# A change to a kernel

A Trainium2 kernel in Tile. Each change is traced through the code before it is run; then its result is given, and at the end why.

## The inputs

From the reference program:

~~~python
D_MODEL = 1024
BATCH = 1
SEQ = 2048
DEPTH = 1
DEC_BATCH = 8
DEC_SEQ = 8
PAST_LEN = 16384
PAGE_SIZE = 128
H_A = 8
DK_A = 128
DV_A = 128
QK_A = H_A * DK_A
D_A = H_A * DV_A
CHUNK = 64
D_B = 1024
CONV_W = 31
PLE_DIM = 256
EPS = 1e-6
SPLIT_SIZES = (QK_A, QK_A, D_A, D_A, D_B, D_B, D_B, D_MODEL, D_MODEL)
N_IN = sum(SPLIT_SIZES)
SPLIT_POINTS = tuple(int(v) for v in np.cumsum(SPLIT_SIZES)[:-1])
kernel_name = "hybrid_hgrn2_conformer_step"
_first_inputs = setup_inputs
_narrow_inputs = setup_inputs
~~~

The reference program's inputs, by name, type and shape:

~~~text
x_prompt: float32 [1, 2048, 1024]
x_sample: float32 [8, 8, 1024]
state_hgrn: float32 [1, 8, 8, 128, 128]
state_conv: float32 [1, 8, 30, 1024]
p_prompt: float32 [1, 1, 2048, 256]
p_sample: float32 [1, 8, 8, 256]
lb_param: float32 [1, 1024]
norm_mix: float32 [1, 1024]
w_in: float32 [1, 1024, 9216]
b_in: float32 [1, 9216]
gnorm_a: float32 [1, 1024]
w_br_a: float32 [1, 1024, 1024]
conv_w: float32 [1, 31, 1024]
conv_b: float32 [1, 1024]
ln_g: float32 [1, 1024]
ln_b: float32 [1, 1024]
w_br_b: float32 [1, 1024, 1024]
w_o: float32 [1, 1024, 1024]
w_ple: float32 [1, 256, 1024]
w_ple_gate: float32 [1, 1024, 1024]
norm_ple: float32 [1, 1024]
norm_final: float32 [1024]
~~~

## The kernel

This version passes the check below. Parts that the changes do not touch are left out, as marked.

~~~python
import bisect
from contextlib import ExitStack
import concourse.bass as bass
import concourse.tile as tile
from concourse import mybir
from concourse._compat import with_exitstack
from concourse.masks import make_identity
F32 = mybir.dt.float32
F32R = mybir.dt.float32r
I32 = mybir.dt.int32
AF = mybir.ActivationFunctionType
ALU = mybir.AluOpType
PSUM = bass.MemoryType.PSUM
DRAM = bass.MemoryType.DRAM
P = 128
KB = 8
D = 1024
NH = 8
SEQ = 2048
NS = 64
T = SEQ + NS
HALF = 1024
G = 512
CW = 31
EPS = 1e-6
TAP_RATIO = 2.2
UNIT_OF = {"q": 0, "f": 1, "v": 2, "za": 3, "ga": 4, "gb": 5, "zb": 6, "ma": 7, "mb": 8}
def view(t, off, dims):
    return bass.AP(t.tensor, t.offset + off, [list(t.ap[0])] + [list(d) for d in dims])
def f32(ap):
    return ap.bitcast(F32)
@with_exitstack
def tile_hybrid_step(
# ... lines 34 to 39 left out
):
    nc = tc.nc
    ctx.enter_context(tc.manual_schedule())
    x_s2 = x_sample.rearrange("b t d -> (b t) d")
    p_s2 = p_sample[0].rearrange("b t d -> (b t) d")
    y_s2 = y_s.rearrange("b t d -> (b t) d")
    dram = ctx.enter_context(tc.tile_pool(name="dram", bufs=1, space=DRAM))
    g_dr = dram.tile([D, T], F32, name="g_dr")
    cv_dr = dram.tile([D, T], F32, name="cv_dr")
    zb_dr = dram.tile([D, T], F32, name="zb_dr")
    ma_dr = dram.tile([D, T], F32, name="ma_dr")
    mb_dr = dram.tile([D, T], F32, name="mb_dr")
    am_dr = dram.tile([D, T], F32, name="am_dr")
    mgh_dr = dram.tile([D, T], F32, name="mgh_dr")
    mgl_dr = dram.tile([D, T], F32, name="mgl_dr")
    const = ctx.enter_context(tc.tile_pool(name="const", bufs=1))
    xres = ctx.enter_context(tc.tile_pool(name="xres", bufs=1))
    st12 = ExitStack()
    wp = st12.enter_context(tc.tile_pool(name="wp", bufs=3, side="right"))
    stg = st12.enter_context(tc.tile_pool(name="stg", bufs=5, side="right"))
    ps_mm = st12.enter_context(tc.tile_pool(name="ps_mm", bufs=3, space=PSUM))
    st1 = ExitStack()
    c1 = st1.enter_context(tc.tile_pool(name="c1", bufs=1))
    h2 = st1.enter_context(tc.tile_pool(name="h2", bufs=2))
    h1 = st1.enter_context(tc.tile_pool(name="h1", bufs=1))
    xp = st1.enter_context(tc.tile_pool(name="xp", bufs=3))
    sm = st1.enter_context(tc.tile_pool(name="sm", bufs=4))
    ps_1 = st1.enter_context(tc.tile_pool(name="ps_1", bufs=1, space=PSUM))
    ident = const.tile([P, P], F32, name="ident")
    make_identity(nc, ident)
    vrow = xp.tile([P, P], F32, tag="xt", name="vrow", bufs=4)
# ... lines 71 to 73 left out
    vcol = const.tile([P, P], F32, name="vcol")
    tr = ps_1.tile([P, G], F32, tag="tr", name="tr")
    nc.tensor.transpose(tr[:, 0:P], vrow, ident)
    nc.vector.tensor_copy(vcol, tr[:, 0:P])
    def bias(kind, j):
        c = UNIT_OF[kind] * 8 + j
        return vcol[:, c:c + 1]
    def vc(i, j):
        c = 72 + 8 * i + j
        return vcol[:, c:c + 1]
    NMIX, GNA, CB, LNG, LNB, NPLE, LBP = range(7)
    mhalf = const.tile([P, 1], F32, name="mhalf")
    nc.vector.memset(mhalf, -0.5)
    epst = const.tile([P, 1], F32, name="epst")
    nc.vector.memset(epst, EPS)
    onest = const.tile([P, P], F32, name="onest")
    nc.vector.memset(onest, 1.0 / D)
    lbv = c1.tile([P, NH], F32, name="lbv")
    oml = c1.tile([P, NH], F32, name="oml")
    lbt = vcol[:, 72 + 8 * LBP:80 + 8 * LBP]
    lmx = c1.tile([P, NH], F32, name="lmx")
# ... lines 95 to 102 left out
    cw_r = xp.tile([CW, D], F32, tag="xt", name="cw_r", bufs=4)
    nc.sync.dma_start(out=cw_r, in_=conv_w[0])
    cw = c1.tile([P, KB, 32], F32, name="cw")
    tr = ps_1.tile([P, G], F32, tag="tr", name="tr")
# ... lines 107 to 109 left out
    dmask = c1.tile([P, 32], F32, name="dmask")
# ... lines 111 to 113 left out
    for h in (1, 2, 4, 8, 16):
        nb = 16 // h
        red = c1.tile([P, 16], F32, name="red", tag="red", bufs=2)
# ... lines 117 to 119 left out
        m = c1.tile([P, 16], I32, name=f"lmask{h}")
        nc.vector.tensor_copy(
            m.rearrange("p (b i) -> p b i", i=h), red[:, 0:nb].unsqueeze(2).broadcast_to([P, nb, h]))
        lmask[h] = m
    smask = c1.tile([NS, 8], F32, name="smask")
    nc.vector.tensor_reduce(
        out=smask, in_=ident[0:NS, 0:NS].rearrange("p (b i) -> p b i", i=8), axis=mybir.AxisListType.X, op=ALU.add)
    lvl = [c1.tile([P, 2, 576], F32, name=f"lvl{i}") for i in range(3)]
    for t in lvl:
        nc.gpsimd.memset(t, 0.0)
    at = c1.tile([P, 4, P], F32, name="at")
    at_s = c1.tile([NS, NS], F32, name="at_s")
    qm = c1.tile([P, 8, NS], F32, name="qm")
    for t in (at, at_s, qm):
        nc.gpsimd.memset(t, 0.0)
    s_all = c1.tile([P, NH, P], F32, name="s_all")
    tails = c1.tile([P, NH, 30], F32, name="tails")
    nc.gpsimd.memset(tails, 0.0)
    d32p = ps_1.tile([P, 5, 96], F32, name="d32p")
    nc.vector.memset(d32p, 0.0)
    units = []
    clock = [0.0]
    class Unit:
        def __init__(self, n, block, xs, c0, evac, extra=0.0):
            self.n, self.block, self.xs, self.c0, self.evac = n, block, xs, c0, evac
            self.pre, self.post = [], []
            self.i = len(units)
            units.append(self)
            clock.append(clock[-1] + n / 512.0 + extra)
    blocks = []
    class Block:
        def __init__(self, src):
            self.src = src
            self.i = len(blocks)
            self.raw = self.hi = self.lo = None
            blocks.append(self)
    def load_raw(b):
        b.raw = wp.tile([P, KB, P], F32, tag="raw", name="raw", bufs=2)
        nc.sync.dma_start(out=b.raw, in_=b.src.rearrange("(k p) c -> p k c", p=P))
    def split_w(b):
        b.hi = wp.tile([P, KB, P], F32R, tag="whi", name="whi")
        b.lo = wp.tile([P, KB, P], F32R, tag="wlo", name="wlo")
        nc.scalar.activation(out=b.hi, in_=b.raw, func=AF.Copy)
        nc.vector.tensor_tensor(out=b.lo, in0=b.raw, in1=f32(b.hi), op=ALU.subtract)
        b.raw = None
    X = {}
    def x_alloc(slot, cap=None):
        cap = cap or (512, 576)[slot]
        X[slot] = (xres.tile([P, KB, cap], F32R, tag=f"x{slot}h", name=f"x{slot}h"),
                   xres.tile([P, KB, cap], F32R, tag=f"x{slot}l", name=f"x{slot}l"))
    xt = {}
    def x_load(b):
        n = P if b < 16 else NS
        t = xp.tile([P, D], F32, tag="xt", name="xt", bufs=4)
        xt[b] = t
        src = x_prompt[0, b * P:(b + 1) * P, :] if b < 16 else x_s2
        nc.sync.dma_start(out=t[0:n], in_=src)
    def x_norm(b):
        n = P if b < 16 else NS
        t = xt[b]
        ss = sm.tile([P, 2], F32, tag="xss", name="xss")
        for e in range(2):
            junk = h1.tile([P, G], F32, tag="kt", name="junk")
            nc.scalar.activation(out=junk[0:n], in_=t[0:n, e * G:(e + 1) * G], func=AF.Square, accum_out=ss[0:n, e:e + 1])
        rs = sm.tile([P, 1], F32, tag="xrs", name="xrs")
        nc.gpsimd.tensor_tensor(out=rs[0:n], in0=ss[0:n, 0:1], in1=ss[0:n, 1:2], op=ALU.add)
        nc.gpsimd.tensor_scalar(out=rs[0:n], in0=rs[0:n], scalar1=1.0 / D, scalar2=EPS, op0=ALU.mult, op1=ALU.add)
        nc.gpsimd.tensor_tensor(out=rs[0:n], in0=rs[0:n], in1=mhalf[0:n], op=ALU.pow)
        nc.vector.tensor_scalar(out=t[0:n], in0=t[0:n], scalar1=rs[0:n], scalar2=None, op0=ALU.mult)
    def x_transpose(slot, bs, pool_tags):
        xh, xl = X[slot]
        bs4 = [b for b in bs if b < 16]
        for k in range(KB):
            pool, tag = pool_tags[k % len(pool_tags)]
            pt = pool.tile([P, G], F32, tag=tag, name="xtr")
            n = P * len(bs4)
# ... lines 196 to 201 left out
    def x_transpose_sample(slot, pool_tags):
        xh, xl = X[slot]
        pool, tag = pool_tags[0]
        pt = pool.tile([P, G], F32, tag=tag, name="xtr")
        for k in range(KB):
            nc.tensor.transpose(pt[:, NS * k:NS * (k + 1)], xt[16][0:NS, P * k:P * (k + 1)], ident[0:NS, 0:NS])
        for k in range(KB):
            nc.scalar.activation(out=xh[:, k, 512:576], in_=pt[:, NS * k:NS * (k + 1)], func=AF.Copy, scale=vc(NMIX, k))
            nc.vector.scalar_tensor_tensor(
                out=xl[:, k, 512:576], in0=pt[:, NS * k:NS * (k + 1)], scalar=vc(NMIX, k),
                in1=f32(xh[:, k, 512:576]), op0=ALU.mult, op1=ALU.subtract)
    todo = []
    pend = []
    now = [0]
    def store(out, in_, lag=0):
        if lag:
            pend.append((now[0] + lag, out, in_))
        else:
            nc.scalar.dma_start(out=out, in_=in_)
    def flush(i):
        keep = [e for e in pend if e[0] > i]
        for e in pend:
            if e[0] <= i:
                nc.scalar.dma_start(out=e[1], in_=e[2])
        pend[:] = keep
    def at_time(t, fn, prio=2):
        todo.append((t, prio, len(todo), fn))
    s_state = {}
    class Hgrn:
        def __init__(self, j, tok0, smp):
            self.j, self.tok0, self.smp = j, tok0, smp
            self.n = 576 if smp else 512
            self.m = 5 if smp else 4
            self.kq = self.rp = self.v = self.za = None
        def alloc_kq(self):
            if self.kq is None:
                self.kq = h2.tile([P, 2, 576], F32, tag="kq", name="kq")
                self.rp = h2.tile([P, 2, 576], F32, tag="rp", name="rp")
                nc.gpsimd.memset(self.rp[:, 0, 0:self.n], 1.0)
        def evac_f(self, ps, o, n):
            self.alloc_kq()
            nc.scalar.activation(out=self.rp[:, 1, o:o + n], in_=ps[:, 0:n], func=AF.Sigmoid, bias=bias("f", self.j))
        def evac_q(self, ps, o, n):
            nc.scalar.activation(out=self.kq[:, 1, o:o + n], in_=ps[:, 0:n], func=AF.Silu, bias=bias("q", self.j))
        def evac_v(self, ps, o, n):
            if o == 0:
                self.vt = h1.tile([P, 576], F32, tag="vt", name="vt")
            nc.scalar.activation(out=self.vt[:, o:o + n], in_=ps[:, 0:n], func=AF.Identity, bias=bias("v", self.j))
        def evac_za(self, ps, o, n):
            if o == 0:
                self.za = h2.tile([P, 576], F32, tag="za", name="za")
            nc.scalar.activation(out=self.za[:, o:o + n], in_=ps[:, 0:n], func=AF.Silu, bias=bias("za", self.j))
        def v_turn(self):
            self.v = h2.tile([P, 4, P], F32, tag="v", name="v")
            pt = ps_1.tile([P, G], F32, tag="tr", name="vtr")
            for c in range(4):
                nc.tensor.transpose(pt[:, P * c:P * (c + 1)], self.vt[:, P * c:P * (c + 1)], ident)
            nc.scalar.activation(out=self.v, in_=pt.rearrange("p (c d) -> p c d", c=4), func=AF.Copy)
        def v_turn_sample(self):
            self.vs = h1.tile([NS, P], F32, tag="vs", name="vs")
            pt = ps_1.tile([P, G], F32, tag="tr", name="vtr")
            nc.tensor.transpose(pt[0:NS, 0:P], self.vt[:, 512:576], ident)
            nc.scalar.activation(out=self.vs, in_=pt[0:NS, 0:P], func=AF.Copy)
            self.s0 = xp.tile([P, 8, P], F32, tag="xt", name="s0", bufs=4)
            nc.sync.dma_start(out=self.s0, in_=state_hgrn[0, :, self.j].rearrange("b k v -> k b v"))
            self.vm = xp.tile([NS, 8, P], F32, tag="xt", name="vm", bufs=4)
            nc.gpsimd.tensor_tensor(
                out=self.vm, in0=self.vs.unsqueeze(1).broadcast_to([NS, 8, P]),
                in1=smask.unsqueeze(2).broadcast_to([NS, 8, P]), op=ALU.mult)
        def prep(self):
            n, j = self.n, self.j
            f = self.rp[:, 1, 0:n]
            nc.vector.tensor_scalar(
                out=f, in0=f, scalar1=oml[:, j:j + 1], scalar2=lbv[:, j:j + 1], op0=ALU.mult, op1=ALU.add)
            nc.scalar.activation(out=self.kq[:, 0, 0:n], in_=f, func=AF.Identity, scale=-1.0, bias=1.0)
            nc.vector.tensor_scalar(out=f, in0=f, scalar1=1e-30, scalar2=None, op0=ALU.max)
        def grow(self, h):
            n = self.n if h <= 4 else 512
            nb = n // (2 * h)
            io = view(self.rp, 0, [[576 + h, 2], [2 * h, nb], [1, h]])
            tt = view(self.rp, 576 + 2 * h - 1, [[-h, 2], [2 * h, nb], [0, h]])
            nc.vector.tensor_tensor(out=io, in0=io, in1=tt, op=ALU.mult)
        def decay(self, h):
            n = self.n if h <= 4 else 512
            nb = n // (2 * h)
            lv = lvl[h.bit_length() % 3]
            if h == 1:
                o, a, b = (view(t, 577, [[2, n // 2]]) for t in (lv, self.kq, self.rp))
            else:
                o, a, b = (view(t, 0, [[576 + h, 2], [2 * h, nb], [1, h]]) for t in (lv, self.kq, self.rp))
            nc.vector.tensor_tensor(out=o, in0=a, in1=b, op=ALU.mult)
        def chunks(self, h):
            for c in range(4):
                yield c, 4
            if self.smp and h <= 4:
                yield 4, 2
        def mm_diag(self):
            for c, nq in self.chunks(0):
                for b in range(nq):
                    o = P * c + 32 * b
                    nc.tensor.matmul(
                        d32p[32 * b:32 * b + 32, c, 0:32], lhsT=self.kq[:, 0, o:o + 32], rhs=self.kq[:, 1, o:o + 32],
                        start=True, stop=True)
        def mm_level(self, h):
            lv = lvl[h.bit_length() % 3]
            kk = self.kq if h == 1 else lv
            if h == 16:
                self.ab = ps_1.tile([P, 4, P], F32, tag="ab", name="ab")
# ... lines 310 to 325 left out
        def evac_diag(self):
            m = self.m
            self.d32 = h1.tile([P, 5, 32], F32, tag="d32", name="d32")
            nc.vector.tensor_tensor(
                out=self.d32[:, 0:m], in0=d32p[:, 0:m, 0:32], in1=dmask.unsqueeze(1).broadcast_to([P, m, 32]),
                op=ALU.mult)
        def evac_level(self, h):
            m = 4 if h > 4 else self.m
            nb = 16 // h
            src = (view(self.ab, 0, [[P, 4], [16, 1], [1, 16]]) if h == 16 else
                   view(d32p, 16 + 16 * h.bit_length(), [[96, m], [h, nb], [1, h]]))
            nc.vector.copy_predicated(
                view(self.d32, h, [[32, m], [2 * h, nb], [1, h]]),
                view(lmask[h], 0, [[0, m], [h, nb], [1, h]]),
                src)
# ... lines 341 to 353 left out
        def final(self):
            n = self.n
            nc.vector.tensor_tensor(
                out=self.kq[:, :, 0:n], in0=self.kq[:, :, 0:n], in1=self.rp[:, :, 0:n], op=ALU.mult)
            if self.smp:
                nc.vector.tensor_copy(
                    view(qm, 0, [[72, 8], [1, 8]]), self.kq[:, 1, 512:576].rearrange("p (b i) -> p b i", i=8))
        def k_turn(self):
            self.kt = h1.tile([P, 4, P], F32, tag="kt", name="kt")
            pt = ps_1.tile([P, G], F32, tag="tr", name="ktr")
            for c in range(4):
                nc.tensor.transpose(pt[:, P * c:P * (c + 1)], self.kq[:, 0, P * c:P * (c + 1)], ident)
            nc.scalar.activation(out=self.kt, in_=pt.rearrange("p (c d) -> p c d", c=4), func=AF.Copy)
        def k_turn_sample(self):
            self.kts = h1.tile([NS, P], F32, tag="kts", name="kts")
            pt = ps_1.tile([P, G], F32, tag="tr", name="ktr")
            nc.tensor.transpose(pt[0:NS, 0:P], self.kq[:, 0, 512:576], ident)
            nc.scalar.activation(out=self.kts, in_=pt[0:NS, 0:P], func=AF.Copy)
        def mm_kv(self):
            self.kv = ps_1.tile([P, 4, P], F32, tag="kv", name="kv")
            for c in range(4):
                nc.tensor.matmul(self.kv[:, c, :], lhsT=self.kt[:, c, :], rhs=self.v[:, c, :], start=True, stop=True)
        def chain(self):
            j = self.j
            prev = s_state.get(j)
            st = h2.tile([P, 4, P], F32, tag="st", name="st")
            self.s = [prev]
            for c in range(4):
                out = st[:, c, :]
                if c == 3 and self.tok0 == HALF - G:
                    out = s_all[:, j, :]
                if prev is None:
                    nc.vector.tensor_copy(out, self.kv[:, c, :])
                else:
# ... lines 388 to 393 left out
            if self.tok0 + G == SEQ:
                store(nh_p[0, 0, j], prev, 1)
        def mm_o(self):
            self.o = ps_1.tile([P, 4, P], F32, tag="o", name="o")
            for c in range(4):
                last = self.s[c] is None
                nc.tensor.matmul(self.o[:, c, :], lhsT=at[:, c, :], rhs=self.v[:, c, :], start=True, stop=last)
                if not last:
                    nc.tensor.matmul(
                        self.o[:, c, :], lhsT=self.kq[:, 1, P * c:P * (c + 1)], rhs=self.s[c], start=False, stop=True)
        def norm(self, o, n, m):
            ss = sm.tile([P, 4], F32, tag="oss", name="oss")
            on = h1.tile([P, 4, P], F32, tag="on", name="on")
            for c in range(m):
                nc.scalar.activation(out=on[0:n, c, :], in_=o[0:n, c, :], func=AF.Square, accum_out=ss[0:n, c:c + 1])
            rs = sm.tile([P, 4], F32, tag="ors", name="ors")
# ... lines 410 to 413 left out
            for c in range(m):
                nc.scalar.activation(out=on[0:n, c, :], in_=o[0:n, c, :], func=AF.Copy, scale=rs[0:n, c:c + 1])
            return on
        def norm_o(self):
            self.on = self.norm(self.o, P, 4)
        def turn_o(self):
            j, t0 = self.j, self.tok0
            pt = ps_1.tile([P, G], F32, tag="tr", name="otr")
            for c in range(4):
                nc.tensor.transpose(pt[:, P * c:P * (c + 1)], self.on[:, c, :], ident)
            g = stg.tile([P, 576], F32, tag="st", name="gst")
            nc.vector.scalar_tensor_tensor(
                out=g[:, 0:G], in0=pt, scalar=vc(GNA, j), in1=self.za[:, 0:G], op0=ALU.mult, op1=ALU.mult)
            store(g_dr[P * j:P * (j + 1), t0:t0 + G], g[:, 0:G], 1)
        def sample_o(self):
            self.os = ps_1.tile([P, 4, P], F32, tag="o", name="os")
            o = self.os[0:NS, 0, :]
            nc.tensor.matmul(o, lhsT=at_s, rhs=self.vs, start=True, stop=False)
            for b in range(8):
                nc.tensor.matmul(o, lhsT=qm[:, b, :], rhs=self.s0[:, b, :], start=False, stop=(b == 7))
        def sample_decay(self):
            dl = self.rp[:, 1, 512:576].rearrange("p (b i) -> p b i", i=8)[:, :, 7:8]
            nc.gpsimd.tensor_tensor(out=self.s0, in0=self.s0, in1=dl.broadcast_to([P, 8, P]), op=ALU.mult)
        def sample_state(self, e):
            kv = ps_1.tile([P, 4, P], F32, tag="kv", name="kvs")
            nc.tensor.matmul(
                kv.rearrange("p b v -> p (b v)"), lhsT=self.kts,
                rhs=self.vm[:, 4 * e:4 * e + 4, :].rearrange("p b v -> p (b v)"), start=True, stop=True)
            s0 = self.s0[:, 4 * e:4 * e + 4, :]
            nc.vector.tensor_tensor(out=s0, in0=s0, in1=kv, op=ALU.add)
            if e:
                store(nh_s[0, :, self.j].rearrange("b k v -> k b v"), self.s0, 1)
        def sample_norm(self):
            self.ons = self.norm(self.os, NS, 1)
        def sample_turn(self):
            j = self.j
            pt = ps_1.tile([P, G], F32, tag="tr", name="otr")
            nc.tensor.transpose(pt[:, 0:NS], self.ons[0:NS, 0, :], ident[0:NS, 0:NS])
            g = stg.tile([P, 576], F32, tag="st", name="gst")
            nc.vector.scalar_tensor_tensor(
                out=g[:, 0:NS], in0=pt[:, 0:NS], scalar=vc(GNA, j), in1=self.za[:, 512:576], op0=ALU.mult, op1=ALU.mult)
            store(g_dr[P * j:P * (j + 1), SEQ:T], g[:, 0:NS], 1)
        def plan(self, t0, tv):
            smp = self.smp
            ev = []
            def put(t, *fns):
                for fn in fns:
                    at_time(t0 + t, fn, 0)
            put(0.0, self.prep)
            put(1.0, self.mm_diag)
# ... lines 464 to 477 left out
            if smp:
# ... lines 479 to 484 left out
                put(9.9, lambda: self.sample_state(1))
            at_time(tv, self.v_turn)
            if self.smp:
                at_time(tv + 1.0, self.v_turn_sample)
    u_prev = {}
    class Conv:
        def __init__(self, j, tok0, smp):
            self.j, self.tok0, self.smp = j, tok0, smp
            self.u = None
        def evac_gb(self, ps, n):
            self.sg = h1.tile([P, G], F32, tag="sg", name="sg")
            nc.scalar.activation(out=self.sg[:, 0:n], in_=ps[:, 0:n], func=AF.Sigmoid, bias=bias("gb", self.j))
        def evac_ga(self, ps, o, n):
            j = self.j
            if self.u is None:
                self.u = h2.tile([P, 30 + G], F32, tag="u", name="u")
                prev = u_prev.get(j)
                prev = tails[:, j, :] if prev is None else prev
                nc.scalar.activation(out=self.u[:, 0:30], in_=prev, func=AF.Copy)
                if self.smp:
                    self.us = h1.tile([P, 8, 38], F32, tag="us", name="us")
# ... lines 506 to 509 left out
            if o + n >= G:
                u_prev[j] = self.u[:, G:G + 30]
                if self.tok0 + G == HALF:
                    nc.vector.tensor_copy(tails[:, j, :], self.u[:, G:G + 30])
                    u_prev[j] = None
            if n > a:
                nc.vector.scalar_tensor_tensor(
                    out=self.us[:, :, 30:38], in0=ps[:, a:n].rearrange("p (b i) -> p b i", i=8), scalar=bias("ga", j),
                    in1=self.sg[:, a:n].rearrange("p (b i) -> p b i", i=8), op0=ALU.add, op1=ALU.mult)
        def taps(self, i0, i1):
            j = self.j
            if i0 == 0:
                self.acc = h2.tile([P, G], F32, tag="acc", name="acc")
# ... lines 523 to 530 left out
            if i1 == CW:
                store(cv_dr[P * j:P * (j + 1), self.tok0:self.tok0 + G], self.acc, 1)
        def state_load(self):
            j = self.j
            self.sc = []
            for e in range(2):
                r = sm.tile([120, P], F32, tag="scr", name="scr", bufs=2)
                nc.sync.dma_start(
                    out=r, in_=state_conv[0, 4 * e:4 * e + 4, :, P * j:P * (j + 1)].rearrange("b r c -> (b r) c"))
                self.sc.append(r)
        def state_in(self):
            j = self.j
            for e in range(2):
                r = self.sc[e]
                pt = ps_1.tile([P, G], F32, tag="tr", name="sctr")
                nc.tensor.transpose(pt[:, 0:120], r, ident[0:120, 0:120])
                nc.scalar.activation(
                    out=self.us[:, 4 * e:4 * e + 4, 0:30], in_=pt[:, 0:120].rearrange("p (b r) -> p b r", r=30), func=AF.Copy)
        def state_copy(self):
            self.so = []
            for e in range(2):
                c = sm.tile([P, 120], F32, tag="sco", name="sco", bufs=2)
                nc.scalar.activation(
                    out=c.rearrange("p (b r) -> p b r", r=30), in_=self.us[:, 4 * e:4 * e + 4, 8:38], func=AF.Copy)
                self.so.append(c)
        def state_out(self):
            j = self.j
            for e in range(2):
                pt = ps_1.tile([P, G], F32, tag="tr", name="sctr")
                nc.tensor.transpose(pt[0:120, 0:P], self.so[e], ident)
                r = sm.tile([120, P], F32, tag="scr", name="scr", bufs=2)
                nc.scalar.activation(out=r, in_=pt[0:120, 0:P], func=AF.Copy)
                store(nc_s[0, 4 * e:4 * e + 4, :, P * j:P * (j + 1)].rearrange("b r c -> (b r) c"), r)
        def tail_out(self):
            j = self.j
            pt = ps_1.tile([P, G], F32, tag="tr", name="sctr")
            nc.tensor.transpose(pt[0:30, 0:P], self.u[:, G:G + 30], ident)
            r = sm.tile([120, P], F32, tag="scr", name="scr", bufs=2)
            nc.scalar.activation(out=r[0:30], in_=pt[0:30, 0:P], func=AF.Copy)
            store(nc_p[0, 0, :, P * j:P * (j + 1)], r[0:30])
        def sample_taps(self, i0, i1):
            j = self.j
            if i0 == 0:
                self.accs = h1.tile([P, 8, 8], F32, tag="accs", name="accs")
# ... lines 575 to 582 left out
            if i1 == CW:
                store(cv_dr[P * j:P * (j + 1), SEQ:T], self.accs.rearrange("p b i -> p (b i)"), 1)
        def plan_state(self, t0):
            at_time(t0 - 1.5, self.state_load)
            at_time(t0, self.state_in)
            at_time(t0 + 1, self.state_copy)
            at_time(t0 + 2, self.state_out)
            at_time(t0 + 3, self.tail_out)
            for i in range(4):
                at_time(t0 + 2 + i, lambda a=8 * i, b=min(8 * i + 8, CW): self.sample_taps(a, b))
    def plan_taps(convs, t0, t1, weight):
        step = 0.05
# ... lines 595 to 599 left out
        for i in range(n):
            acc += ws[i]
            while k < len(jobs) and acc >= total * (k + 0.5) / len(jobs):
                c, tap = jobs[k]
                at_time(t0 + step * i, lambda c=c, tap=tap: c.taps(tap, tap + 1))
                k += 1
        for c, tap in jobs[k:]:
            at_time(t1, lambda c=c, tap=tap: c.taps(tap, tap + 1))
    def spill(dr, j, func, kind, ps, t0, n):
        s = stg.tile([P, 576], F32, tag="st", name="sp")
        nc.scalar.activation(out=s[:, 0:n], in_=ps[:, 0:n], func=func, bias=bias(kind, j))
        store(dr[P * j:P * (j + 1), t0:t0 + n], s[:, 0:n])
    halves = [
        [(0, 0, 0, 512), (1, 512, 0, 512)],
        [(0, 1024, 0, 512), (1, 1536, 0, 256), (1, 1792, 256, 320)],
    ]
    def plan_head(hf, j):
# ... lines 617 to 663 left out
        else:
            plan_taps(cv, t_u[0] + 0.1, t_u[0] + length - 0.1,
                      lambda t: 1.0 if t < b or a + length < t < b + length else TAP_RATIO)
        if hf == 1:
            cv[1].plan_state(t_u[1] + 0.1)
    for hf in range(2):
        for j in range(NH):
            plan_head(hf, j)
    class GLoad:
        def __init__(self, slot, t0, n):
            self.slot, self.t0, self.n = slot, t0, n
            self.parts = []
        def load(self, pool, tag, shape, bufs, k0, k1, o, n):
            t = pool.tile(shape, F32, tag=tag, name="gl", bufs=bufs)
            v = view(t, 0, [[shape[-1] if len(shape) == 3 else n, k1 - k0], [1, n]])
            t0 = self.t0 + o
            nc.sync.dma_start(out=v, in_=g_dr[P * k0:P * k1, t0:t0 + n].rearrange("(k p) t -> p k t", p=P))
            self.parts.append((v, k0, k1, o, n))
        def split(self):
            x_alloc(self.slot)
            xh, xl = X[self.slot]
            for v, k0, k1, o, n in self.parts:
                for k in range(k0, k1):
                    nc.scalar.activation(out=xh[:, k, o:o + n], in_=v[:, k - k0, :], func=AF.Copy)
                    nc.vector.tensor_tensor(
                        out=xl[:, k, o:o + n], in0=v[:, k - k0, :], in1=f32(xh[:, k, o:o + n]), op=ALU.subtract)
    def gate_tile(name):
        pool = late.get("pool") or p2.get("sb")
        if pool is None:
            return stg.tile([P, 576], F32, tag="st", name=name)
        return pool.tile([P, G], F32, tag="gate", name=name, bufs=3)
    def evac_a(dm, t0, n):
        rows = slice(P * dm, P * (dm + 1))
        box = {}
        def pre():
            box["m"] = gate_tile("mal")
            nc.sync.dma_start(out=box["m"][:, 0:n], in_=ma_dr[rows, t0:t0 + n])
        def evac(ps):
            s = stg.tile([P, 576], F32, tag="st", name="ams")
            nc.vector.tensor_tensor(out=s[:, 0:n], in0=ps[:, 0:n], in1=box["m"][:, 0:n], op=ALU.mult)
            store(am_dr[rows, t0:t0 + n], s[:, 0:n], 1)
        return pre, evac
    def evac_b(dm, t0, n):
        rows = slice(P * dm, P * (dm + 1))
        box = {}
        def pre():
            box["m"] = gate_tile("mbl")
            nc.sync.dma_start(out=box["m"][:, 0:n], in_=mb_dr[rows, t0:t0 + n])
            box["a"] = stg.tile([P, 576], F32, tag="st", name="aml")
            nc.sync.dma_start(out=box["a"][:, 0:n], in_=am_dr[rows, t0:t0 + n])
        def evac(ps):
            m, a = box["m"][:, 0:n], box["a"][:, 0:n]
            nc.vector.tensor_tensor(out=m, in0=ps[:, 0:n], in1=m, op=ALU.mult)
            nc.gpsimd.tensor_tensor(out=a, in0=m, in1=a, op=ALU.add)
            pool = late.get("pool") or p2["sb"]
            hi = pool.tile([P, G], F32R, tag="mh", name="mh", bufs=2)
            lo = pool.tile([P, G], F32R, tag="ml", name="ml", bufs=2)
            nc.scalar.activation(out=hi[:, 0:n], in_=a, func=AF.Copy)
            nc.vector.tensor_tensor(out=lo[:, 0:n], in0=a, in1=f32(hi[:, 0:n]), op=ALU.subtract)
            store(mgh_dr[rows, t0:t0 + n], f32(hi[:, 0:n]))
            store(mgl_dr[rows, t0:t0 + n], f32(lo[:, 0:n]), 1)
        return pre, evac
    t_a = [None, None]
    t_b = [None, None]
    first = {}
    for which, w, times, ev in (("a", w_br_a, t_a, evac_a), ("b", w_br_b, t_b, evac_b)):
        for hf in range(2):
            parts = halves[hf]
            times[hf] = clock[-1]
            first[which, hf] = len(units)
            for dm in range(KB):
                b = Block(w[0][:, P * dm:P * (dm + 1)])
                for s, t0, c0, n in parts:
                    pre, e = ev(dm, t0, n)
                    u = Unit(n, b, s, c0, e)
                    u.loads = pre
    t_end = clock[-1]
    p2 = {}
    def open_p2():
        flush(10 ** 6)
        st1.close()
        st2 = ExitStack()
        p2["st"] = st2
        p2["sb"] = st2.enter_context(tc.tile_pool(name="p2", bufs=1, reuse_waits="tile"))
        p2["ps"] = st2.enter_context(tc.tile_pool(name="p2ps", bufs=1, space=PSUM, reuse_waits="tile"))
    class LnGroup:
        def __init__(self, slot, t0, n):
            self.slot, self.t0, self.n = slot, t0, n
        def load(self):
            n, t0 = self.n, self.t0
            self.cv = p2["sb"].tile([P, KB, 320], F32, tag="cv", name="cv", bufs=6)
            nc.sync.dma_start(out=self.cv[:, :, 0:n], in_=cv_dr[:, t0:t0 + n].rearrange("(k p) t -> p k t", p=P))
        def mean(self):
            n = self.n
            self.sum = p2["sb"].tile([P, 320], F32, tag="sum", name="sum", bufs=2)
            nc.vector.tensor_reduce(
                out=self.sum[:, 0:n], in_=self.cv[:, :, 0:n].rearrange("p k t -> p t k"), axis=mybir.AxisListType.X,
                op=ALU.add)
        def mean_mm(self):
            n = self.n
            self.mu = p2["ps"].tile([P, 320], F32, tag="mu", name="mu")
            nc.tensor.matmul(self.mu[:, 0:n], lhsT=onest, rhs=self.sum[:, 0:n], start=True, stop=True)
        def center(self):
            n = self.n
            self.sum = p2["sb"].tile([P, 320], F32, tag="sum", name="sum", bufs=2)
            for k in range(KB):
                c = self.cv[:, k, 0:n]
                nc.vector.tensor_tensor(out=c, in0=c, in1=self.mu[:, 0:n], op=ALU.subtract)
                if k == 0:
                    nc.scalar.activation(out=self.sum[:, 0:n], in_=c, func=AF.Square)
                else:
                    sq = p2["sb"].tile([P, 320], F32, tag="sq", name="sq", bufs=3)
                    nc.scalar.activation(out=sq[:, 0:n], in_=c, func=AF.Square)
                    nc.gpsimd.tensor_tensor(out=self.sum[:, 0:n], in0=self.sum[:, 0:n], in1=sq[:, 0:n], op=ALU.add)
        def var_mm(self):
            n = self.n
            self.vr = p2["ps"].tile([P, 320], F32, tag="vr", name="vr")
            nc.tensor.matmul(self.vr[:, 0:n], lhsT=onest, rhs=self.sum[:, 0:n], start=True, stop=True)
        def rstd(self):
            n = self.n
            self.rs = p2["sb"].tile([P, 320], F32, tag="rs", name="rs", bufs=2)
            nc.scalar.activation(out=self.rs[:, 0:n], in_=self.vr[:, 0:n], func=AF.Sqrt, bias=epst)
            nc.vector.reciprocal(out=self.rs[:, 0:n], in_=self.rs[:, 0:n])
        def load_z(self):
            n, t0 = self.n, self.t0
            self.z = p2["sb"].tile([P, KB, 320], F32, tag="zb", name="zb")
            nc.sync.dma_start(out=self.z[:, :, 0:n], in_=zb_dr[:, t0:t0 + n].rearrange("(k p) t -> p k t", p=P))
        def scale(self):
            n = self.n
            for k in range(KB):
                c = self.cv[:, k, 0:n]
                nc.vector.tensor_tensor(out=c, in0=c, in1=self.rs[:, 0:n], op=ALU.mult)
                nc.scalar.activation(out=c, in_=c, func=AF.Silu, scale=vc(LNG, k), bias=vc(LNB, k))
                nc.gpsimd.tensor_tensor(out=c, in0=c, in1=self.z[:, k, 0:n], op=ALU.mult)
        def split(self):
            n = self.n
            xh, xl = X[self.slot]
            o = self.t0 - (0, 512, 1024, 1536)[min(self.t0 // 512, 3)]
            for k in range(KB):
                c = self.cv[:, k, 0:n]
                nc.scalar.activation(out=xh[:, k, o:o + n], in_=c, func=AF.Copy)
                nc.vector.tensor_tensor(out=xl[:, k, o:o + n], in0=c, in1=f32(xh[:, k, o:o + n]), op=ALU.subtract)
# ... lines 806 to 819 left out
    def norms(bs):
        def go():
            for b in bs:
                x_norm(b)
        return go
    units[0].pre.append(norms((4, 5, 6, 7)))
    units[1].post.append(lambda: x_transpose(1, [4, 5, 6, 7], mmt))
    h1_first = next(u.i for u in units if u.block.i == 9 * NH)
    def h1_pre():
        for b in (8, 9, 10, 11):
            x_load(b)
    def h1_c():
        x_alloc(0)
        x_transpose(0, [8, 9, 10, 11], mmt)
        for b in (12, 13, 14, 15):
            x_load(b)
    def h1_d():
        x_alloc(1)
        x_transpose(1, [12, 13, 14, 15], mmt)
        x_load(16)
    def h1_s():
        x_norm(16)
        x_transpose_sample(1, mmt)
    units[h1_first - 7].pre.append(h1_pre)
    units[h1_first - 4].pre.append(norms((8, 9, 10, 11)))
    units[h1_first - 2].post.insert(0, h1_c)
    units[h1_first].pre.append(norms((12, 13, 14, 15)))
    units[h1_first + 1].post.insert(0, h1_d)
    units[h1_first + 3].post.insert(0, h1_s)
    fa0, fa1, fb0, fb1 = (first[k] for k in (("a", 0), ("a", 1), ("b", 0), ("b", 1)))
    ga = [GLoad(0, 0, 512), GLoad(1, 512, 512), GLoad(0, 1024, 512), GLoad(1, 1536, 576)]
    te = t_a[0]
    for k in (0, 2):
        at_time(te - 3, lambda k=k: ga[0].load(xp, "xt", [P, D], 4, k, k + 2, 0, G), 3)
    for tag, k in (("kq", 0), ("rp", 2)):
        at_time(te - 3, lambda tag=tag, k=k: ga[1].load(h2, tag, [P, 2, 576], 2, k, k + 2, 0, G), 3)
        at_time(te - 0.5, lambda tag=tag, k=k: ga[1].load(h2, tag, [P, 2, 576], 2, k + 4, k + 6, 0, G), 3)
    for k in range(4, KB):
        at_time(te - 3.1, lambda k=k: ga[0].load(stg, "st", [P, 576], 5, k, k + 1, 0, G), 3)
    cvt = dict(tag="cv", shape=[P, KB, 320], bufs=6, k0=0, k1=KB)
    for i, (g, o, n) in enumerate(((2, 0, 256), (2, 256, 256), (3, 0, 256), (3, 256, 320))):
        at_time(te + 7.5 + i, lambda g=g, o=o, n=n: ga[g].load(p2["sb"], o=o, n=n, **cvt), 3)
    units[fa0 - 3].post.append(ga[0].split)
    units[fa0 - 1].post.append(ga[1].split)
    units[fa1 - 2].post.append(ga[2].split)
    units[fa1 - 1].post.append(ga[3].split)
    late = {}
    def big_w(src, hi, lo, k, e, pool, n=G):
        r = pool.tile([P, G], F32, tag="bwr", name="bwr", bufs=2)
        nc.sync.dma_start(out=r, in_=src[P * k:P * (k + 1), G * e:G * (e + 1)])
        nc.scalar.activation(out=hi[:, k, 0:G], in_=r, func=AF.Copy)
        nc.vector.tensor_tensor(out=lo[:, k, 0:G], in0=r, in1=f32(hi[:, k, 0:G]), op=ALU.subtract)
    def open_p3():
        flush(10 ** 6)
        p2["st"].close()
        pool = ctx.enter_context(tc.tile_pool(name="p3w", bufs=1, reuse_waits="tile"))
        late["wo"] = [(pool.tile([P, KB, G], F32R, name=f"woh{e}"), pool.tile([P, KB, G], F32R, name=f"wol{e}"))
                    for e in range(2)]
        late["io"] = pool
        late["pool"] = st12.enter_context(tc.tile_pool(name="p3r", bufs=1, side="right", reuse_waits="tile"))
    def load_wo(e, k):
        big_w(w_o[0], late["wo"][e][0], late["wo"][e][1], k, e, late["pool"])
    class Out:
        def __init__(self, b):
            self.b = b
            self.n = P if b < 16 else NS
        def load(self):
            b, n = self.b, self.n
            io = late["io"] if b % 2 == 0 else p3
            self.mh = io.tile([P, KB, P], F32R, tag="mgh", name="mgh", bufs=1)
            self.ml = io.tile([P, KB, P], F32R, tag="mgl", name="mgl", bufs=1)
            for t, dr in ((self.mh, mgh_dr), (self.ml, mgl_dr)):
                nc.sync.dma_start(out=f32(t[:, :, 0:n]), in_=dr[:, b * P:b * P + n].rearrange("(k p) t -> p k t", p=P))
            io = late["io"] if b % 3 == 0 else p3
            self.h = io.tile([P, D], F32, tag="h", name="h", bufs=1 if b % 3 == 0 else 2)
            nc.sync.dma_start(out=self.h[0:n], in_=x_prompt[0, b * P:(b + 1) * P, :] if b < 16 else x_s2)
        def load_p(self):
            b, n = self.b, self.n
            self.p = p3.tile([P, 256], F32, tag="p", name="p")
            nc.sync.dma_start(out=self.p[0:n], in_=p_prompt[0, 0, b * P:(b + 1) * P, :] if b < 16 else p_s2)
        def gemm(self, lh, ll, w, e, kn, sl=None):
            n = self.n
            ps = ps3.tile([P, G], F32, tag="ps", name="ps")
            s = slice(0, G) if sl is None else sl
            for k in range(kn):
                for i, (a, c) in enumerate(((lh, w[0]), (lh, w[1]), (ll, w[0]))):
                    nc.tensor.matmul(
                        ps[0:n], lhsT=a[:, k, 0:n], rhs=c[:, k, s],
                        start=(k == 0 and i == 0), stop=(k == kn - 1 and i == 2))
            return ps
        def out_proj(self):
            n = self.n
            for e in range(2):
                ps = self.gemm(self.mh, self.ml, wo[e], e, KB)
                h = self.h[0:n, e * G:(e + 1) * G]
                nc.vector.tensor_tensor(out=h, in0=ps[0:n], in1=h, op=ALU.add)
            rs = rstd(self.h, n)
            self.hs = p3.tile([P, D], F32, tag="hs", name="hs", bufs=1)
            nc.vector.tensor_scalar(out=self.hs[0:n], in0=self.h[0:n], scalar1=rs[0:n], scalar2=None, op0=ALU.mult)
        def turn_p(self):
            n = self.n
            self.ph = p3.tile([P, 2, P], F32R, tag="ph", name="ph", bufs=1)
            self.pl = p3.tile([P, 2, P], F32R, tag="pl", name="pl", bufs=1)
            pt = ps3.tile([P, 4, P], F32, tag="ps", name="pt")
            for i in range(2):
                nc.tensor.transpose(pt[:, i, 0:n], self.p[0:n, P * i:P * (i + 1)], ident[0:n, 0:n])
            nc.scalar.activation(out=self.ph[:, :, 0:n], in_=pt[:, 0:2, 0:n], func=AF.Copy)
            nc.vector.tensor_tensor(
                out=self.pl[:, :, 0:n], in0=pt[:, 0:2, 0:n], in1=f32(self.ph[:, :, 0:n]), op=ALU.subtract)
        def turn(self):
            n = self.n
            self.th = p3.tile([P, KB, P], F32R, tag="th", name="th", bufs=1)
            self.tl = p3.tile([P, KB, P], F32R, tag="tl", name="tl", bufs=1)
            for e in range(2):
                pt = ps3.tile([P, 4, P], F32, tag="ps", name="pt")
# ... lines 935 to 943 left out
        def gate(self):
            n, b = self.n, self.b
            for e in range(2):
                pp = self.gemm(self.ph, self.pl, (wph, wpl), e, 2, slice(G * e, G * (e + 1)))
                pg = self.gemm(self.th, self.tl, wg[e], e, KB)
                g = p3.tile([P, G], F32, tag="g", name="g")
# ... lines 950 to 955 left out
                out=self.h[0:n], in0=self.h[0:n], scalar=rs[0:n], in1=nfin[0:n], op0=ALU.mult, op1=ALU.mult)
            nc.scalar.dma_start(out=y_p[0, b * P:(b + 1) * P, :] if b < 16 else y_s2, in_=self.h[0:n])
    outs = [Out(b) for b in range(17)]
    lns = [LnGroup(s, t0, n) for s, t0, n in (
        (0, 0, 256), (0, 256, 256), (1, 512, 256), (1, 768, 256),
        (0, 1024, 256), (0, 1280, 256), (1, 1536, 256), (1, 1792, 320))]
    at_time(t_a[0] + 6.5, open_p2, 4)
    def ln_plan(g, t0):
        for dt, fn in ((0, g.load), (2, g.mean), (4, g.mean_mm), (5, g.center), (8, g.var_mm), (9, g.rstd),
                       (9.1, g.load_z), (10.5, g.scale)):
            at_time(t0 + dt, fn)
    for i in range(4):
        ln_plan(lns[i], t_a[0] + (8.1, 9.8, 16.8, 18.5)[i])
        ln_plan(lns[4 + i], (t_a[0] + (20.2, 21.9)[i]) if i < 2 else (t_b[0] + (0.3, 2.0)[i - 2]))
    def fill(slot, a, b):
        def go():
            x_alloc(slot)
            a.split()
            b.split()
        return go
    at_time(t_b[1] + 0.5, open_p3, 3)
    jobs = [lambda e=e, k=k: load_wo(e, k) for e in range(2) for k in range(KB)]
    for i, fn in enumerate(jobs):
        at_time(t_b[1] + 1.1 + 0.7 * i, fn, 3)
    at_time(t_b[1] + 13, lambda: outs[0].load(), 3)
    units[fb0 - 3].post.append(fill(0, lns[0], lns[1]))
    units[fb0 - 1].post.append(fill(1, lns[2], lns[3]))
    units[fb1 - 2].post.append(fill(0, lns[4], lns[5]))
    units[fb1 - 1].post.append(fill(1, lns[6], lns[7]))
    slots = {}
    for t, prio, n, fn in todo:
        i = min(bisect.bisect_right(clock, t + 1e-6) - 1, len(units) - 1)
        slots.setdefault(i, []).append((prio, t, n, fn))
    uses = {}
    for u in units:
        uses.setdefault(u.block.i, []).append(u.i)
    for b in range(1, len(blocks)):
        i = uses[b - 1][0]
        if b >= 3:
            i = max(i, uses[b - 3][-1])
        slots.setdefault(i, []).append((1, 0.0, b, lambda b=b: split_w(blocks[b])))
        if b + 2 < len(blocks):
            slots[i].append((1, 0.5, b, lambda b=b: load_raw(blocks[b + 2])))
    for i, u in enumerate(units):
        now[0] = i
        for fn in u.pre:
            fn()
        if getattr(u, "loads", None):
            u.loads()
        ps = ps_mm.tile([P, G], F32, tag="mm", name="mm")
        xh, xl = X[u.xs]
        sl = slice(u.c0, u.c0 + u.n)
        for k in range(KB):
            for w, x in ((u.block.hi, xh), (u.block.hi, xl), (u.block.lo, xh)):
                nc.tensor.matmul(
                    ps[:, 0:u.n], lhsT=w[:, k, :], rhs=x[:, k, sl],
                    start=(k == 0 and w is u.block.hi and x is xh), stop=(k == KB - 1 and w is u.block.lo))
        for _, _, _, fn in sorted(slots.get(i, []), key=lambda e: e[:3]):
            fn()
        for fn in u.post:
            fn()
        u.evac(ps)
        flush(i)
    flush(10 ** 6)
    st12.close()
    wo, wg = late["wo"], [None, None]
    ps3 = ctx.enter_context(tc.tile_pool(name="ps3", bufs=8, space=PSUM, reuse_waits="tile"))
    p3 = ctx.enter_context(tc.tile_pool(name="p3", bufs=2, reuse_waits="tile"))
    nfin = p3.tile([P, D], F32, name="nfin", bufs=1)
    wph = p3.tile([P, 2, D], F32R, name="wph", bufs=1)
    wpl = p3.tile([P, 2, D], F32R, name="wpl", bufs=1)
    def split_late(src, hi, lo, i):
        r = p3.tile([P, G], F32, tag=("bwr", "g")[i % 2], name="bwr")
        nc.sync.dma_start(out=r, in_=src)
        nc.scalar.activation(out=hi, in_=r, func=AF.Copy)
        nc.vector.tensor_tensor(out=lo, in0=r, in1=f32(hi), op=ALU.subtract)
    def late_weights():
        for k in range(2):
            for e in range(2):
                c = slice(G * e, G * (e + 1))
                split_late(w_ple[0][P * k:P * (k + 1), c], wph[:, k, c], wpl[:, k, c], e)
        for e in range(2):
            x_alloc(e, G)
            for k in range(KB):
                split_late(w_ple_gate[0][P * k:P * (k + 1), G * e:G * (e + 1)], X[e][0][:, k, :], X[e][1][:, k, :], k)
            wg[e] = X[e]
        nc.sync.dma_start(out=nfin, in_=norm_final.rearrange("(a d) -> a d", a=1).broadcast_to([P, D]))
    def rstd(t, n):
        ss = p3.tile([P, 2], F32, tag="ss", name="ss", bufs=4)
        for e in range(2):
            junk = p3.tile([P, G], F32, tag="g", name="junk")
            nc.scalar.activation(out=junk[0:n], in_=t[0:n, e * G:(e + 1) * G], func=AF.Square, accum_out=ss[0:n, e:e + 1])
        rs = p3.tile([P, 1], F32, tag="rs3", name="rs3", bufs=4)
        nc.gpsimd.tensor_tensor(out=rs[0:n], in0=ss[0:n, 0:1], in1=ss[0:n, 1:2], op=ALU.add)
        nc.gpsimd.tensor_scalar(out=rs[0:n], in0=rs[0:n], scalar1=1.0 / D, scalar2=EPS, op0=ALU.mult, op1=ALU.add)
        nc.gpsimd.tensor_tensor(out=rs[0:n], in0=rs[0:n], in1=mhalf[0:n], op=ALU.pow)
        return rs
    outs[1].load()
    outs[0].out_proj()
    outs[0].load_p()
    late_weights()
    outs[0].turn_p()
    for b in range(17):
        outs[b].turn()
        if b + 1 < 17:
            outs[b + 1].load_p()
            outs[b + 1].out_proj()
            if b + 2 < 17:
                outs[b + 2].load()
        outs[b].gate()
        if b + 1 < 17:
            outs[b + 1].turn_p()
_INS = ['x_prompt', 'x_sample', 'state_hgrn', 'state_conv', 'p_prompt', 'p_sample', 'lb_param', 'norm_mix', 'w_in',
        'b_in', 'gnorm_a', 'w_br_a', 'conv_w', 'conv_b', 'ln_g', 'ln_b', 'w_br_b', 'w_o', 'w_ple', 'w_ple_gate',
        'norm_ple', 'norm_final']
_OUTS = [((1, 2048, 1024), 'float32'), ((8, 8, 1024), 'float32'), ((1, 1, 8, 128, 128), 'float32'),
         ((1, 1, 30, 1024), 'float32'), ((1, 8, 8, 128, 128), 'float32'), ((1, 8, 30, 1024), 'float32')]
def kernel(**inputs):
    import numpy as _np
    import concourse.bacc as _bacc
    import concourse.tile as _tile
    from concourse import mybir as _mybir
# ... lines 1078 to 1080 left out
    for name in _INS:
        a = _np.ascontiguousarray(inputs[name])
        arrays[f"in_{name}_dram"] = a
        args.append(nc.dram_tensor(f"in_{name}_dram", a.shape, _mybir.dt.from_np(a.dtype), kind="ExternalInput").ap())
    for i, (shape, dtype) in enumerate(_OUTS):
        dt = _mybir.dt.from_np(_np.dtype(dtype))
        args.append(nc.dram_tensor(f"out_{i}_dram", shape, dt, kind="ExternalOutput").ap())
    with _tile.TileContext(nc) as tc:
        tile_hybrid_step(tc, *args)
    r = _run(nc, [arrays], core_ids=[0])
    return tuple(r.results[0][f"out_{i}_dram"] for i in range(len(_OUTS)))
~~~

## The check

Each version is built for the chip and then run in the instruction-level simulator with its race detector on. The run must end, and the outputs must be finite and agree with the reference within bounds. A version can fail by a data race, a semaphore race, a deadlock, NaN or inf, wrong values, a read of memory that it has not written, or a refusal by the build. The simulator fills memory that was never written with NaN and refuses most reads of bytes that still belong to an earlier tile. Tile gives a tile its slot at its first write; tiles of one tag take their slots in the order in which the code first writes them, while other ready work may be reordered; a deadlock over slots is found when the kernel is built.

## Change 1, to the kernel above

~~~diff
--- before.py
+++ after.py
@@ -142,7 +142,7 @@
     class Unit:
         def __init__(self, n, block, xs, c0, evac, extra=0.0):
             self.n, self.block, self.xs, self.c0, self.evac = n, block, xs, c0, evac
-            self.pre, self.post = [], []
+            self.pre, self.post, self.loads = [], [], None
             self.i = len(units)
             units.append(self)
             clock.append(clock[-1] + n / 512.0 + extra)
@@ -691,7 +691,7 @@
         pool = late.get("pool") or p2.get("sb")
         if pool is None:
             return stg.tile([P, 576], F32, tag="st", name=name)
-        return pool.tile([P, G], F32, tag="gate", name=name, bufs=3)
+        return pool.tile([P, G], F32, tag="gate", name=name, bufs=4)
     def evac_a(dm, t0, n):
         rows = slice(P * dm, P * (dm + 1))
         box = {}
@@ -772,7 +772,7 @@
                 if k == 0:
                     nc.scalar.activation(out=self.sum[:, 0:n], in_=c, func=AF.Square)
                 else:
-                    sq = p2["sb"].tile([P, 320], F32, tag="sq", name="sq", bufs=3)
+                    sq = p2["sb"].tile([P, 320], F32, tag="sq", name="sq", bufs=2)
                     nc.scalar.activation(out=sq[:, 0:n], in_=c, func=AF.Square)
                     nc.gpsimd.tensor_tensor(out=self.sum[:, 0:n], in0=self.sum[:, 0:n], in1=sq[:, 0:n], op=ALU.add)
         def var_mm(self):
@@ -883,15 +883,18 @@
         def __init__(self, b):
             self.b = b
             self.n = P if b < 16 else NS
-        def load(self):
+        def load_m(self):
             b, n = self.b, self.n
             io = late["io"] if b % 2 == 0 else p3
             self.mh = io.tile([P, KB, P], F32R, tag="mgh", name="mgh", bufs=1)
             self.ml = io.tile([P, KB, P], F32R, tag="mgl", name="mgl", bufs=1)
             for t, dr in ((self.mh, mgh_dr), (self.ml, mgl_dr)):
                 nc.sync.dma_start(out=f32(t[:, :, 0:n]), in_=dr[:, b * P:b * P + n].rearrange("(k p) t -> p k t", p=P))
-            io = late["io"] if b % 3 == 0 else p3
-            self.h = io.tile([P, D], F32, tag="h", name="h", bufs=1 if b % 3 == 0 else 2)
+        def load(self):
+            b, n = self.b, self.n
+            if b:
+                self.load_m()
+            self.h = p3.tile([P, D], F32, tag="h", name="h", bufs=3)
             nc.sync.dma_start(out=self.h[0:n], in_=x_prompt[0, b * P:(b + 1) * P, :] if b < 16 else x_s2)
         def load_p(self):
             b, n = self.b, self.n
@@ -977,7 +980,7 @@
     jobs = [lambda e=e, k=k: load_wo(e, k) for e in range(2) for k in range(KB)]
     for i, fn in enumerate(jobs):
         at_time(t_b[1] + 1.1 + 0.7 * i, fn, 3)
-    at_time(t_b[1] + 13, lambda: outs[0].load(), 3)
+    at_time(t_b[1] + 13, lambda: outs[0].load_m(), 3)
     units[fb0 - 3].post.append(fill(0, lns[0], lns[1]))
     units[fb0 - 1].post.append(fill(1, lns[2], lns[3]))
     units[fb1 - 2].post.append(fill(0, lns[4], lns[5]))
@@ -1000,8 +1003,10 @@
         now[0] = i
         for fn in u.pre:
             fn()
-        if getattr(u, "loads", None):
-            u.loads()
+        for v in units[i:i + 3]:
+            if v.loads:
+                v.loads()
+                v.loads = None
         ps = ps_mm.tile([P, G], F32, tag="mm", name="mm")
         xh, xl = X[u.xs]
         sl = slice(u.c0, u.c0 + u.n)
@@ -1050,6 +1055,7 @@
         nc.gpsimd.tensor_scalar(out=rs[0:n], in0=rs[0:n], scalar1=1.0 / D, scalar2=EPS, op0=ALU.mult, op1=ALU.add)
         nc.gpsimd.tensor_tensor(out=rs[0:n], in0=rs[0:n], in1=mhalf[0:n], op=ALU.pow)
         return rs
+    outs[0].load()
     outs[1].load()
     outs[0].out_proj()
     outs[0].load_p()
~~~

### Trace

1. Hunks in order.
 - `Unit.__init__`: adds `self.loads = None`.
 - `gate_tile`: tag `gate`, `bufs` 3 to 4, each slot 2048 bytes per partition.
 - `center`: tag `sq`, `bufs` 3 to 2, each 1280 bytes.
 - `Out`: `load_m` split out for tags `mgh` and `mgl`. Tag `h` moves entirely to `p3` with 3 bufs (was 1 in `p3w` plus 2 in `p3`), and `load` calls `load_m` only for `b != 0`.
 - The call at `t_b[1] + 13` becomes `load_m`.
 - Main loop: each unit runs the loads of units i, i+1 and i+2. This touches tags `gate` and `st`, and DRAM tiles `ma_dr`, `mb_dr`, `am_dr`.
 - Tail: `outs[0].load()` is added before `outs[1].load()`.

2. `loads`. The creation loop still does `u.loads = pre` after construction, so the `None` default is overwritten for branch units only. In the loop, `v.loads = None` prevents a second call. The first trip with any work is i = fa0-2 (only fa0). At fa0-1 it is only fa0+1, and from fa0 on it is only i+2. At the end, `units[i:i+3]` shortens safely. Each `box` is filled before its `evac`.

3. Is a DRAM region read before it is written? The load for fa0 reads `ma_dr` rows 0:128, tokens 0:512, which belongs to half 0; nine-block heads of half 1 lie in between. For b half 0, the load at fb0-2 reads `am_dr` of half 0 while a half 1 is finishing. For fb1, the load at fb1-2 reads `am_dr` tokens 1024:1536 of dm 0, stored at fa1+1. There are 16 b units between. These writes come earlier in the code, so the dependency exists.

4. Space in p2, in bytes per partition.
 - p2: `cv` 6 x 10240 = 61440, `sum` 2560, `sq` 2560, `rs` 2560, `zb` 10240, `gate` 8192, `mh` and `ml` 8192. Total 95744.
 - `xres`: 2 x 16384 + 2 x 18432 = 69632. `wp`: 8 x 4096 = 32768. `stg`: 5 x 2304 = 11520. Printed `const` tiles: about 1600.
 - Sum 211264, against about 208 KiB usable, the figure the Trainium skill gives on its SBUF page. It fits by about 1,500.

5. Space in the tail.
 - `const` 1600, `xres` 69632, `p3w` 4 x 16384 + 8192 = 73728.
 - `p3`: `nfin` 4096, `wph` and `wpl` 16384, `bwr` and `g` 8192, `mgh` and `mgl` 8192, `h` 12288, `p` 2048, `hs` 4096, `ph` and `pl` 2048, `th` and `tl` 8192, small ones about 256. Sum 65792.
 - Total 210752, unchanged overall because one `h` slot moved from one pool to the other.

6. `h` with three slots: `outs[0].load()`, `outs[1].load()`, then in trip b = 0 `outs[2].load()` comes before `outs[0].gate()`. Three are live. In trip 1, h(3) takes the slot of h(0), whose last reader is the output DMA in `gate` of trip 0. That closes. `outs[0].mh` is set by `load_m` during unit time t_b[1]+13, before `out_proj`, and its tokens 0:128 are of b half 0.

7. `sq` with 2 slots: each is written by ScalarE and read by GpSimd immediately after in code order. At most one is unread when the next is created, so two suffice.

8. Tag `st`, 5 slots, in the a phase before `open_p2` (time te+6.5). Unit i writes mal(i+2), then `ams(i)` in `evac`. `store(..., 1)` from unit i-1 goes out in `flush(i)`, after `evac`. Live when ams(i) is first written: mal(i), mal(i+1), mal(i+2), ams(i-1), and the new one. That is exactly 5. The unchanged code had 3.

9. Does anything else take tag `st` there? `turn_o` and `sample_turn` make `gst` tiles stored with lag 1. One of them in units fa0+1 to about fa0+5 would make 6 live tiles. ams(i)'s write would then wait for a `flush` that comes later. The offsets of `turn_o` are in omitted lines of `plan` and `plan_head`, so this stays open. Before fa0, `ga[0].split` in the post of fa0-3 has released four `st` tiles before mal(fa0) is taken at fa0-2, so that edge is fine. A strictly cyclic slot order would also give ams(i) the slot of mal(i), which the same instruction reads; a free pool avoids that. Neither is needed for a finding.

10. In the b phase, `aml` on tag `st`: three live, and no new `st` tile in `evac_b`. At the seam fb0-1: aml(fb0), aml(fb0+1), ams(fb0-2), ams(fb0-1) gives 4. `gate` has three live of four. Fine.

11. The pool change at `open_p3`, `at_time(t_b[1] + 0.5, open_p3, 3)`. Half 1 units last 1.0, 0.5 and 0.625. So it runs in the slots of unit fb1, after that unit's loads. Which pool holds each gate tile? `gate_tile` picks `late.get("pool") or p2.get("sb")` at load time.
 - Before the change: only m(fb1) was in p2 when it closed, read in `evac` of fb1 itself.
 - Now: m(fb1) loaded at fb1-2, m(fb1+1) at fb1-1, m(fb1+2) at fb1 ahead of the slots. All three are in p2, and two are read in later units.

12. Who writes over them first? `p2["st"].close()` gives back the left side, and `p3w` opens at the same base with `woh0`, `wol0`, `woh1`, `wol1`, covering 65536 bytes. In p2, `gate` is the first tag requested: `open_p2` runs at te+6.5 with priority 4, the next unit's load asks for `gate`, and the first `cv` comes only at te+7.5. Laid out in request order, `gate` occupies bytes 0:8192 of p2, under `woh0` (0:16384). Even another placement would need `gate` in the last 30208 of 95744 bytes to miss the four weight tiles.

13. When is `woh0` written? `load_wo(0, 0)` is at t_b[1]+1.1, which is unit fb1+1 (start 1.0, end 1.5). Its slots run before `u.evac(ps)` of fb1+1 and well before `evac` of fb1+2. Under `reuse_waits="tile"`, the ScalarE write `activation(out=hi[:, k, 0:G], in_=r, ...)` must wait for release of the overlapped gate tiles, which depends on all their accessors.

14. Follow the wait. m(fb1+1) is read by VectorE `tensor_tensor(out=m, in0=ps[:, 0:n], in1=m)` and then GpSimd. On VectorE, `big_w`'s `tensor_tensor(out=lo[:, k, 0:G], in0=r, in1=f32(hi...))` stands ahead of it and needs `hi` from ScalarE. The Trainium skill's TensorE page has ScalarE and VectorE as strict FIFO, and `manual_schedule` keeps code order. So ScalarE `hi` waits for VectorE's `m` product, which stands behind VectorE `lo`, which waits for `hi`. The cycle closes. m(fb1+2) repeats it one unit later.

15. Was this cycle present before? m(fb1+1) was then loaded at fb1+1, when `late["pool"]` existed, so it sat in `p3r` on the right side. m(fb1) was consumed in `evac` of fb1, ahead of `load_wo`. So no cycle existed; the two-unit lookahead creates it.

16. Ranking. Step 14 needs only the overlap of `gate` with `woh0` or `wol0`; step 9 rests on unseen offsets. Step 14 ends in a wait cycle found at build. If the new pool's waits ignored accessors coded later, the result would be an overwritten gate tile instead, which is the less likely form. Forecast: deadlock.

Verdict before the run: it deadlocks (chance of passing: 12 in 100).

### Result

The version deadlocked.

~~~text
DeadlockException: Deadlock detected!
Tile mm_22583 (needed by I-22584, InstMatmult from kernel.py::1015) is waiting for a slot of tag 'mm' (without tag= or offset=, a tile's tag is its name) of pool 'ps_mm' (bufs=3); all of that tag's slots are held by mm_22454, mm_22495, mm_22536.
If the tiles on a line above must be live at the same time, raise bufs= for their tag or give some of them another tag.
  line 1094, in kernel: with _tile.TileContext(nc) as tc:
~~~

## Trying a fix

Step 14 found it: mm_22454, mm_22495 and mm_22536 fit units fb1+1 to fb1+3 (spacings 41, 41, 47), filling `ps_mm` (bufs=3); mm_22583 waits at fb1+4. A repair can keep later units' gate tiles out of closing `p2`; pausing lookahead there preserves it elsewhere.

~~~diff
--- before.py
+++ after.py
@@ -1005,5 +1005,5 @@
             fn()
         for v in units[i:i + 3]:
-            if v.loads:
+            if v.loads and (v.i <= fb1 or late.get("pool")):
                 v.loads()
                 v.loads = None
~~~

Only m(fb1) remains in p2 when it closes, and its evac precedes load_wo(0, 0). Unit fb1+1 then loads its own gate tile and the next two from p3r: three live of four, and three aml tiles of five. Lookahead resumes from there. The new p3r total still fits by the printed sizes. The main risk is a hidden fault in the reordered h loads or space taken by omitted tiles; a pass is likely. Chance of passing: 87 in 100.

The patched version passed the check.

The pass confirms that delaying the loads of fb1+1 and fb1+2 until `late["pool"]` exists removes the cycle; it was not run on a chip. It does not prove the id matching, or any hunk alone. The patch cures the fault. It gives up lookahead at this seam: fb1+1 loads at its own unit, fb1+2 one unit ahead. The other hunks stay.

## Why change 1 failed

The code prints only the argument `reuse_waits="tile"`. Read as its name says, a new pool's writer waits for the old tile's accessors, so none of those may stand behind it in its own chain. The earlier kernel loaded each gate at its own unit. There fb1+1 already used `late["pool"]`, and the only gate left in `p2` was read in fb1, ahead of every `load_wo`.

On a chip. The build stops while the instructions are being ordered, so no program exists and nothing reaches a chip.

The trace in hindsight. Steps 11 to 14 decided it: the gates prefetched into p2, the `load_wo` write over them and the ScalarE/VectorE cycle. The patched version changes only when loads past fb1 may start, and it passes.

Step 3's "There are 16 b units between" miscounts: from fa1+2 to fb1-3 stand 22 `a` units and 14 `b` units. Its conclusion holds.

Step 9 rested on left-out offsets in `plan` and `plan_head`. The patched version keeps that `st` pressure in the `a` phase and passes, so it does not deadlock there. Step 12's exact placement and step 14's "`manual_schedule` keeps code order" are assumptions about the builder that the results fit but do not print.

To carry over. When tile loads are moved several units ahead, check each pool closing inside the lookahead: a tile taken from the old pool but read later can block the first write of the pool that reuses its bytes, and that write may stand ahead of the read on the same engines.
